# A change to a kernel

A Trainium2 kernel in raw Bass for eight cores. Each change is traced through the code before it is run; then its result is given, and at the end why.

## The inputs

From the reference program:

~~~python
D_MODEL = 1024
BATCH = 8
SEQ = 2048
DEPTH = 2
DEC_BATCH = 128
DEC_SEQ = 1
PAST_LEN = 16384
N_EVEN = (DEPTH + 1) // 2
N_ODD = DEPTH // 2
EPS = 1e-6
MEM_LEN = 256
X_HEADS = 4
X_HEAD_DIM = D_MODEL // X_HEADS
D_A = D_MODEL // 2
CONV_A_W = 31
D_B = D_MODEL // 2
POOL_WINDOWS = (2, 4, 8, 16)
MAX_POOL = 16
POOL_GROUP_DIM = D_B // len(POOL_WINDOWS)
D_C = D_MODEL // 2
C_HEADS = 4
C_HEAD_DIM = D_C // C_HEADS
CHUNK = 128
D_D = D_MODEL // 2
CONV_D_W = 3
D_FF = ((8 * D_MODEL + 3 * 256 - 1) // (3 * 256)) * 256
def setup_inputs(seed: int = 0) -> dict:
    key = jax.random.key(seed)
    ks = iter(jax.random.split(key, 40))
    f_in_even = 2 * D_A + D_B
    f_in_odd = 2 * D_C + 3 * D_D
    return {
        'x_prompt': _nrm(next(ks), (BATCH, SEQ, D_MODEL), 1.0),
        'x_sample': _nrm(next(ks), (DEC_BATCH, DEC_SEQ, D_MODEL), 1.0),
        'mem_prompt': _nrm(next(ks), (BATCH, MEM_LEN, D_MODEL), 1.0),
        'state_convA': _nrm(next(ks), (N_EVEN, DEC_BATCH, CONV_A_W - 1, D_A), 0.5),
        'state_poolB': _nrm(next(ks), (N_EVEN, DEC_BATCH, MAX_POOL - 1, D_B), 1.0),
        'state_convD': _nrm(next(ks), (N_ODD, DEC_BATCH, CONV_D_W - 1, D_D), 0.5),
        'cache_mem_k': _nrm(next(ks), (DEPTH, DEC_BATCH, MEM_LEN, X_HEADS, X_HEAD_DIM), 1.0),
        'cache_mem_v': _nrm(next(ks), (DEPTH, DEC_BATCH, MEM_LEN, X_HEADS, X_HEAD_DIM), 1.0),
        'norm_mix': 1.0 + _nrm(next(ks), (DEPTH, D_MODEL), 0.01),
        'norm_x': 1.0 + _nrm(next(ks), (DEPTH, D_MODEL), 0.01),
        'norm_ffn': 1.0 + _nrm(next(ks), (DEPTH, D_MODEL), 0.01),
        'norm_final': 1.0 + _nrm(next(ks), (D_MODEL,), 0.01),
        'w_in_even': _nrm(next(ks), (N_EVEN, D_MODEL, f_in_even), D_MODEL ** -0.5),
        'conv_a_w': _nrm(next(ks), (N_EVEN, CONV_A_W, D_A), CONV_A_W ** -0.5),
        'conv_a_b': _nrm(next(ks), (N_EVEN, D_A), 0.01),
        'ln_a_g': 1.0 + _nrm(next(ks), (N_EVEN, D_A), 0.01),
        'ln_a_b': _nrm(next(ks), (N_EVEN, D_A), 0.01),
        'pool_b_w': _nrm(next(ks), (N_EVEN, len(POOL_WINDOWS), POOL_GROUP_DIM, POOL_GROUP_DIM), POOL_GROUP_DIM ** -0.5),
        'pool_b_scale': 1.0 + _nrm(next(ks), (N_EVEN, D_B), 0.1),
        'w_out_even': _nrm(next(ks), (N_EVEN, D_A + D_B, D_MODEL), (D_A + D_B) ** -0.5),
        'w_in_odd': _nrm(next(ks), (N_ODD, D_MODEL, f_in_odd), D_MODEL ** -0.5),
        'ln_c_g': 1.0 + _nrm(next(ks), (N_ODD, D_C), 0.01),
        'ln_c_b': _nrm(next(ks), (N_ODD, D_C), 0.01),
        'ws_c': _nrm(next(ks), (N_ODD, C_HEADS, CHUNK, CHUNK), CHUNK ** -0.5),
        'bs_c': 1.0 + _nrm(next(ks), (N_ODD, C_HEADS, CHUNK), 0.01),
        'conv_d_w': _nrm(next(ks), (N_ODD, CONV_D_W, D_D), CONV_D_W ** -0.5),
        'w_out_odd': _nrm(next(ks), (N_ODD, D_C + D_D, D_MODEL), (D_C + D_D) ** -0.5),
        'wq_x': _nrm(next(ks), (DEPTH, D_MODEL, D_MODEL), D_MODEL ** -0.5),
        'wk_x': _nrm(next(ks), (DEPTH, D_MODEL, D_MODEL), D_MODEL ** -0.5),
        'wv_x': _nrm(next(ks), (DEPTH, D_MODEL, D_MODEL), D_MODEL ** -0.5),
        'wo_x': _nrm(next(ks), (DEPTH, D_MODEL, D_MODEL), D_MODEL ** -0.5),
        'w_gate': _nrm(next(ks), (DEPTH, D_MODEL, D_FF), D_MODEL ** -0.5),
        'w_up': _nrm(next(ks), (DEPTH, D_MODEL, D_FF), D_MODEL ** -0.5),
        'w_down': _nrm(next(ks), (DEPTH, D_FF, D_MODEL), D_FF ** -0.5),
    }
~~~

## The kernel

This version passes the check below. Parts that the changes do not touch are left out, as marked.

~~~python
import numpy as np
import concourse.bass as bass
import concourse.mybir as mybir
from concourse.bass_utils import run_bass_kernel_spmd
from contextlib import ExitStack
F32 = mybir.dt.float32
BF16 = mybir.dt.bfloat16
I32 = mybir.dt.int32
ALU = mybir.AluOpType
AF = mybir.ActivationFunctionType
AX = mybir.AxisListType
NCORE = 8
D = 1024
SEQ = 2048
NS = 16
DFF = 2816
EPS = 1e-6
S = "s"
PT4 = (0, 1, 2, 3)
G_MIX, G_X, G_FFN = 0, 16, 32
C_AB, C_LAG, C_LAB, C_PBS, C_LCG, C_LCB, C_DW, C_W30 = 56, 60, 64, 68, 72, 76, 80, 92
NPRM = 96
FFN = [((0, 2), (2, 2)), ((4, 3), (7, 3)), ((10, 3), (13, 3)), ((16, 3), (19, 3))]
UNITS = [(g, f, n) for g, us in enumerate(FFN) for f, n in us]
def g_first(g):
    return FFN[g][0][0]
def g_len(g):
    return sum(n for _, n in FFN[g])
# ... lines 29 to 35 stand in the diff
    "p_const", "p_raw", "p_wsf",
    "m_prm", "m_mem", "m_hist", "m_kv", "m_x", "m_rms", "m_even", "m_conv", "m_ln", "m_pool", "m_out", "m_tok", "m_kt",
    "m_q", "m_s", "m_pt", "m_o", "m_skt", "m_ss", "m_sp", "m_so", "m_sot", "m_g", "m_u", "m_d", "m_oddu", "m_v", "m_gate", "m_odd", "m_y", "m_kv1", "m_kt1",
    "a_mem", "a_stg", "a_x", "a_sq", "a_ln", "a_rstd", "a_sig", "a_zb", "a_cab", "a_csq", "a_lnt", "a_lny", "a_pooly", "a_tok", "a_kt",
    "a_q", "a_p", "a_pt", "a_o", "a_skt", "a_sexp", "a_sot", "a_silu", "a_u", "a_vr", "a_vs", "a_gc", "a_ysq", "a_yr", "a_kv1",
    "v_const", "v_prm", "v_hist", "v_h", "v_ht", "v_add", "v_zh", "v_za", "v_sconv", "v_lnt", "v_lny", "v_pool", "v_pooled", "v_zbh",
# ... lines 42 to 44 left out
class Table:
# ... lines 46 to 48 left out
        self.before = {}
        self.after = {}
# ... lines 51 to 57 left out
    def tick(self, kind, key, by=1, frees=None):
        self.n[kind] += by
        self.value[kind, key] = self.n[kind]
# ... lines 61 to 63 left out
    def land(self, kind, key):
        return self.tick(kind, key, 16)
    def bank(self, key, hold=False):
# ... lines 67 to 73 left out
        self.before[key] = self.last[b]
# ... lines 75 to 80 left out
class Engine:
# ... lines 82 to 85 left out
    def wait_ge(self, kind, key):
        self.wait_value(kind, self.t.value[kind, key] if self.e.real else self.t.value.get((kind, key), 1))
# ... lines 88 to 91 left out
    def bank(self, key, hold=False):
# ... lines 93 to 98 left out
    def then_inc(self, sem, by):
        return self
    def wait_ge(self, sem, v):
        return self
# ... lines 103 to 121 left out
def build_program():
# ... lines 123 to 127 left out
    x_p = din("x_p", [SEQ, D]); x_s = din("x_s", [NS, D]); mem = din("mem", [256, D])
# ... lines 129 to 144 left out
    with ExitStack() as es:
        T = Table()
# ... lines 147 to 150 left out
        hA = sbt("hA", [128, 8192], F32)
# ... lines 152 to 177 left out
        yS = sbt("yS", [128, 8, NS], BF16)
        rstdS = sbt("rstdS", [128, NS], F32)
        tS = sbt("tS", [128, 8, NS], F32)
        aS = [sbt("aS%d" % i, [128, 4, NS], F32) for i in range(4)]
# ... lines 182 to 187 left out
        slots = sbt("slots", [128, 12288], F32)
        WW = 11640
        W = sbt("W", [128, WW], F32)
        pb = [es.enter_context(nc.psum_tensor("pb%d" % i, [128, 512], F32)) for i in range(8)]
        def av(region, off, shape, dt):
            n = 1
            for s in shape[1:]:
                n *= s
            words = n if dt in (F32, I32) else (n + 1) // 2
            w0 = off // 4
            ap = region[0:shape[0], w0:w0 + words]
            if dt != F32:
                ap = ap.bitcast(dt)
            if len(shape) >= 3:
                names = "abcdef"[:len(shape) - 1]
                kw = {names[i]: shape[i + 1] for i in range(1, len(names))}
                ap = ap.rearrange("p (%s) -> p %s" % (" ".join(names), " ".join(names)), **kw)
            return ap
        def bf(b):
            return pb[b][:, :].bitcast(BF16)
        def bk(key):
            return pb[T.bank_of[key]]
        hT = [av(hA, 8192 * i, [128, 8, 512], BF16) for i in PT4]
        S3 = 16384
# ... lines 212 to 214 left out
        Win = av(slots, 0, [128, 8, 1536], BF16)
        Wout_e = av(slots, 24576, [128, 8, D], BF16)
        CW = av(slots, 40960, [128, 128, 32], BF16)
        ca = av(hA, S3, [128, 4, 512], F32)
        yTe = av(hA, S3 + 8192, [128, 8, 512], BF16)
# ... lines 220 to 223 left out
        za = av(W, 36080, [128, 4, 542], BF16)
        pooled = av(W, 40416, [128, 4, 512], BF16)
        csq = av(W, 40416, [128, 4, 512], BF16)
# ... lines 227 to 233 stand in the diff
        kvw = [av(x2w, 0, [128, 8, 512], BF16), av(x2w, 8192, [128, 8, 512], BF16), av(x3w, 4096, [128, 8, 512], BF16)]
        memT = av(x3w, 0, [128, 8, 256], BF16)
        stg = [av(x3w, 12288 + 2048 * i, [128, 512], F32) for i in range(2)]
        memB = av(x3w, 4096, [128, 2, D], BF16)
        xsS = av(W, 10368, [NS, D], F32)
# ... lines 239 to 243 left out
        sta = ktw[0:120, 0:1024].rearrange("p (j f) -> p j f", f=256)
        wrep = vpw[0:120, 0:256]
        stb = vpw[0:120, 256:768].rearrange("p (j f) -> p j f", f=256)
        mem1 = KT[:, :, :].rearrange("p a b -> p (a b)").rearrange("p (c f) -> p c f", f=D)
# ... lines 248 to 254 left out
        Wq = av(slots, 0, [128, 8, D], BF16)
        PT = av(slots, 16384, [128, 8, 512], BF16)
        oT = av(slots, 24576, [128, 8, 512], BF16)
        Wo = av(slots, 32768, [128, 8, D], BF16)
# ... lines 259 to 261 left out
        KV = [av(W, o, [128, 2, D], BF16) for o in (30720, 34816, 22528)]
        KTs = av(W, 22528, [128, 8, 256], BF16)
        q_tm = av(W, 26624, [NS, D], BF16)
# ... lines 265 to 275 left out
        bC = av(slots, 18432, [128, 512], F32)
        bsH = av(slots, 20480, [1, 512], BF16)
        bsL = av(slots, 21504, [1, 512], BF16)
        WD = [av(slots, 24576 + 12288 * i, [128, 8, 3, 256], BF16) for i in range(2)]
        Wout_o = av(hA, S3, [128, 8, D], BF16)
# ... lines 281 to 283 left out
        yTo = av(W, 22528, [128, 8, 512], BF16)
        gd = av(W, 30720, [128, 4, 514], F32)
        toko = [av(W, 38944 + 2048 * i, [128, 512], F32) for i in range(2)]
        gF = av(W, 30720, [128, D], F32)
        ys = [av(W, 35008, [128, D], F32), av(W, 39104, [128, D], F32), av(hA, 0, [128, D], F32), av(hA, 4096, [128, D], F32)]
        def hbuf(n, t):
            return hT[t] if n[:3] == "ffn" else hT[t % 2]
        def gcol(n):
            return {"mix0": G_MIX, "mix1": G_MIX + 8, "x0": G_X, "x1": G_X + 8, "ffn0": G_FFN, "ffn1": G_FFN + 8}[n]
        def x_ready(n, t):
            if n == "mix0":
                return "a_x", t
            o = {"x0": "m0", "ffn0": "a0", "x1": "m1", "ffn1": "a1"}.get(n)
# ... lines 297 to 310 left out
        def sp_prog(p):
            e = p.e
# ... lines 313 to 330 stand in the diff
            e.dma_start(out=o_sd[:, 0:1, :], in_=st_d[:, 1:2, :]).then_inc(*T.land("d_odd", "sd"))
            e.dma_start(out=ws00[:], in_=ws_c[0, :, 0, 0].partition_broadcast(128), allow_slow_non_contiguous=True).then_inc(*T.land("d_w00", 0))
            e.dma_start(out=bs0[:], in_=bs_c[0, :, 0].partition_broadcast(128), allow_slow_non_contiguous=True).then_inc(*T.land("d_w00", 1))
            for i, (key, dst, n) in enumerate((("sa", o_sa[:, 29, :], NS), ("sb", o_sb[:, 14, :], NS), ("pa", o_pa[:, :], 30), ("pb", o_pb[:, :], 15))):
                p.wait_ge("a_tok", key)
                e.dma_start(out=dst, in_=tok[i % 2][0:n, :]).then_inc(*T.land("d_otok%d" % (i % 2), key))
# ... lines 337 to 344 left out
            e.dma_start(out=wsf, in_=ws_c[0].rearrange("h i j -> i h j")).then_inc(*T.land("d_wsf", 0))
            e.dma_start(out=std, in_=st_d[:, :, :]).then_inc(*T.land("d_histd", 0))
            e.dma_start(out=wdrep, in_=conv_d_w[0, 0:2, :].partition_broadcast(NS)).then_inc(*T.land("d_histd", 1))
            e.dma_start(out=bsF, in_=bs_c[0].rearrange("h i -> (h i)").partition_broadcast(1)).then_inc(*T.land("d_bs", 0))
# ... lines 349 to 351 left out
            for i, (key, dst, n) in enumerate((("sc", o_sc[:, :], NS), ("sd", o_sd[:, 1, :], NS))):
                p.wait_ge("a_tok", key)
                e.dma_start(out=dst, in_=toko[i][0:n, :]).then_inc(*T.land("d_otok%d" % i, key))
# ... lines 355 to 357 left out
            e.dma_start(out=o_pd[:, :], in_=toko[0][0:2, :]).then_inc(*T.land("d_otok0", "pd"))
# ... lines 359 to 361 left out
            for t in PT4:
                sp_y(p, t)
# ... lines 364 to 377 stand in the diff
            if t:
                p.wait_ge("m_conv", (t - 1, c0 + 1))
# ... lines 380 to 385 left out
        def sp_hist(p, hf):
            cols = slice(256 * hf, 256 * hf + 256)
            if hf == 0:
                for s in (2, 3):
                    p.wait_ge("m_x", (3, s, 1))
            else:
                p.wait_ge("m_hist", ("b", 0))
            for j in range(4):
                p.e.dma_start(out=sta[:, j, :], in_=st_a[4 * j:4 * j + 4, :, cols].rearrange("n k f -> (n k) f")).then_inc(*T.land("d_hista", (hf, j)))
                p.e.dma_start(out=wrep[30 * j:30 * j + 30, :], in_=conv_a_w[0, 0:30, cols]).then_inc(*T.land("d_hista", (hf, 4 + j)))
            for j in range(2):
                p.e.dma_start(out=stb[:, j, :], in_=st_b[8 * j:8 * j + 8, :, cols].rearrange("n k f -> (n k) f")).then_inc(*T.land("d_histb", (hf, j)))
# ... lines 398 to 409 left out
        def pool_prog(p):
# ... lines 411 to 435 left out
            e.dma_start(out=poolw[:], in_=pool_b_w[0].rearrange("g c e -> c g e")).then_inc(*T.land("d_poolw", 0))
            e.dma_start(out=memB, in_=mem.rearrange("(c p) f -> p c f", p=128)).then_inc(*T.land("d_mem", 0))
# ... lines 438 to 458 left out
            p.wait_ge("d_wsf", 0)
# ... lines 460 to 472 left out
        def pool_w(p, dst, src, lo, hi, kind, key):
            src = src.rearrange("(k p) f -> p k f", p=128)
            for k0 in range(0, 8, 2):
                p.e.dma_start(out=dst[:, k0:k0 + 2, :], in_=src[:, k0:k0 + 2, lo:hi]).then_inc(*T.land(kind, key))
# ... lines 477 to 516 left out
        def pool_attn(p, l):
            if l == 0:
# ... lines 519 to 521 left out
                p.wait_ge("m_out", ("m0", 3, 7))
# ... lines 523 to 578 left out
        def pe_prog(p):
# ... lines 580 to 582 left out
            p.wait_ge("d_r1", C_W30)
            b = p.bank("prm")
            e.transpose(out=pb[b][:, 0:128], in_=R1, identity=ident_f[:]).then_inc(*T.tick("m_prm", "prm"))
            p.wait_ge("d_w4", 7)
# ... lines 587 to 589 left out
            pe_rms(p, "mix0", 0)
            p.wait_ge("d_xsmp", 0)
# ... lines 592 to 594 left out
            i.then_inc(*T.tick("m_x", S))
            pe_rms(p, "mix0", S)
# ... lines 597 to 599 left out
            pe_rms(p, "mix0", 1)
            pe_pool(p, 0)
            pe_conv(p, 0)
# ... lines 603 to 605 left out
            for t in (1, 2):
                pe_x(p, t + 1, (0, 1))
                pe_out(p, "m0", Wout_e, yTe, t - 1, (0, 4))
                pe_x(p, t + 1, (2, 3))
                pe_out(p, "m0", Wout_e, yTe, t - 1, (4, 8))
                pe_rms(p, "mix0", t + 1)
                if t == 1:
                    pe_kv(p, 2)
                pe_pool(p, t)
                pe_conv(p, t)
                pe_in(p, t + 1)
# ... lines 617 to 640 stand in the diff
            pe_v(p, 0)
            pe_u(p, 0)
            pe_chb(p, 0)
            pe_chb_sample(p)
            pe_ln(p, "c", S)
            for t in PT4:
                pe_gate(p, t)
                if t < 3:
                    pe_v(p, t + 1)
                    p.wait_ge("d_wodd", 0)
                    pe_out(p, "m1", Wout_o, yTo, t)
                    if t == 0:
                        pe_out_sample(p, "m1", Wout_o, yS)
                    pe_rms(p, *(("mix1", t + 2) if t < 2 else ("x1", 0)))
                    pe_u(p, t + 1)
                    pe_chb(p, t + 1)
                    if t == 0:
                        pe_rms(p, "x1", S)
                        pe_tok(p, "sc", lambda c: aS[1][:, c, :], NS, ("a_lny", ("c", S, 3)))
# ... lines 660 to 672 stand in the diff
                        kc = kq * 4 + k4
                        inst = e.transpose(out=pb[b][:, k4 * 128:(k4 + 1) * 128], in_=xs[i][:, kc * 128:(kc + 1) * 128], identity=ident_f[:])
                    inst.then_inc(*T.tick("m_x", (t, s, kq)))
        def pe_mem(p):
            p.wait_ge("v_const", "id")
            p.wait_ge("d_mem", 0)
# ... lines 679 to 683 left out
        def pe_rms(p, n, t):
            p.wait_ge("a_sq", (n, t))
            b = p.bank(("rms", n, t))
            if t == S:
                group(p, pb[b][:, 0:NS], [(ones_rms[:], hS[:, k, :]) for k in range(8)]).then_inc(*T.tick("m_rms", (n, t)))
            else:
                group(p, pb[b][:, :], [(ones_rms[:], hbuf(n, t)[:, k, :]) for k in range(8)]).then_inc(*T.tick("m_rms", (n, t)))
        def pe_hist(p, hf):
# ... lines 692 to 699 left out
            p.wait_ge("d_histb", (hf, 1))
# ... lines 701 to 778 left out
        def pe_conv(p, t):
            if t == 0:
                p.wait_ge("v_prm", "CW")
            for c in range(4):
                p.wait_ge("d_z4%d" % (c // 2), (t, 3, 3))
                b = p.bank(("conv", t, c))
                for q in range(8):
                    for j in range(4):
                        i = p.e.matmul(pb[b][32 * j:32 * j + 32, :], lhsT=CW[:, q * 16 + 4 * c + j, :], rhs=Z4[:, c, j, 4 * q:4 * q + 512], start=q == 0, stop=q == 7,
                                       tile_position=(0, 32 * j))
                i.then_inc(*T.tick("m_conv", (t, c)))
        def pe_pool(p, t):
            p.wait_ge("d_poolw", 0)
            for g in range(4):
                p.wait_ge("v_pooled", (t, g))
                b = p.bank(("pool", t, g))
                p.e.matmul(pb[b][:, :], lhsT=poolw[:, g, :], rhs=pooled[:, g, :], start=True, stop=True).then_inc(*T.tick("m_pool", (t, g)))
        def pe_pool_sample(p):
            p.wait_ge("v_pooled", S)
            b = p.bank("pools")
            for g in range(4):
                i = p.e.matmul(pb[b][:, g * NS:(g + 1) * NS], lhsT=poolw[:, g, :], rhs=bS[0][:, g, :], start=True, stop=True)
            i.then_inc(*T.tick("m_pool", S))
        def pe_ln(p, n, t):
            if t == S:
                p.wait_ge("a_csq", (n, S))
                b = p.bank(("lns", n))
                group(p, pb[b][:, 0:NS], [(ones_ln[:], bS[0][:, c, :]) for c in range(4)])
                group(p, pb[b][:, NS:2 * NS], [(ones_ln[:], bS[1][:, c, :]) for c in range(4)]).then_inc(*T.tick("m_ln", (n, S)))
                return
            p.wait_ge("a_csq", (t, 3))
            for k, src in (("lnm", yTe), ("lnq", csq)):
                b = p.bank((k, t))
                group(p, pb[b][:, :], [(ones_ln[:], src[:, c, :]) for c in range(4)]).then_inc(*T.tick("m_ln", (t, k)))
        def pe_out(p, n, w, src, t, part=(0, 8)):
            if part[0] == 0:
                if n == "m0":
                    p.wait_ge("d_wout", 0)
                    p.wait_ge("a_lny", (t, 3))
                    p.wait_ge("a_pooly", (t, 3))
                elif n == "m1":
                    p.wait_ge("v_yg", (t, 3))
                    p.wait_ge("v_dy", (t, 3))
                else:
                    p.wait_ge("a_o", (int(n[1]), t, 7))
            for oc in range(*part):
                b = p.bank(("out", n, t, oc))
                group(p, pb[b][:, :], [(w[:, kc, oc * 128:(oc + 1) * 128], src[:, kc, :]) for kc in range(8)]).then_inc(*T.tick("m_out", (n, t, oc)))
        def pe_out_sample(p, n, w, src):
            if n == "m0":
                p.wait_ge("a_lny", ("a", S, 3))
                p.wait_ge("a_pooly", S)
            elif n == "m1":
                p.wait_ge("v_dy", S)
            else:
                p.wait_ge("a_o", (int(n[1]), S))
            b = p.bank(("out", n, S))
            for oc in range(8):
                i = group(p, pb[b][:, oc * NS:(oc + 1) * NS], [(w[:, kc, oc * 128:(oc + 1) * 128], src[:, kc, :]) for kc in range(8)])
            i.then_inc(*T.tick("m_out", (n, S)))
        def pe_tok(p, key, srcs, nrow, after):
            p.wait_ge(*after)
            b = p.bank(("tok", key))
            for c in range(4):
                i = p.e.transpose(out=pb[b][0:nrow, c * 128:(c + 1) * 128], in_=srcs(c), identity=ident_f[:])
            i.then_inc(*T.tick("m_tok", key))
        def pe_q(p, l, t, lo, hi):
            if lo == 0:
# ... lines 847 to 853 stand in the diff
                tk = slice(s * 128, (s + 1) * 128)
                p.wait_ge("a_q", (l, t, 7))
# ... lines 856 to 874 left out
            def filler(t, part):
                if part < 2:
                    r = (4 * part, 4 * part + 4)
                    if t == 0:
                        mixer_out(r)
                    else:
                        if t == 1 and part == 0:
                            p.wait_ge("d_wo", l)
                        pe_out(p, "a%d" % l, Wo, oT, t - 1, r)
                elif t < 3:
                    pe_q(p, l, t + 1, *((0, 3), (3, 6), (6, 8))[part - 2])
# ... lines 886 to 894 stand in the diff
                scores(t, 0)
                scores(t, 1)
# ... lines 897 to 906 left out
                if t < 2:
                    pe_rms(p, "x%d" % l, t + 2)
                if t == 3:
                    pe_rms(p, "ffn%d" % l, 2)
# ... lines 911 to 919 left out
                elif t == 0:
# ... lines 921 to 924 left out
                if 0 < t < 3:
                    pe_rms(p, "ffn%d" % l, t - 1)
# ... lines 927 to 929 left out
            pe_out(p, "a%d" % l, Wo, oT, 3)
# ... lines 931 to 1014 left out
        def pe_down(p, l, g, t, part=(0, 8)):
# ... lines 1016 to 1101 left out
        def act_prog(p):
# ... lines 1103 to 1105 left out
            def rows(r0, src, n):
                e.dma_start(out=R1[r0:r0 + n, :], in_=src.rearrange("(c p) -> c p", p=128) if n <= 8 else src.rearrange("l (c p) -> (l c) p", p=128)).then_inc(*T.land("d_r1", r0))
# ... lines 1108 to 1111 left out
            for q in range(8):
                n = 4 if q < 7 else 3
                e.dma_start(out=R2[q * 16:(q + 1) * 16, 0:32 * n].rearrange("g (s c) -> g s c", c=32),
                            in_=conv_a_w[0, 4 * q:4 * q + n, :].rearrange("s (g c) -> g s c", c=32)).then_inc(*T.land("d_w4", q))
            act_x(p, 0, range(4))
            act_sq(p, "mix0", 0)
            p.wait_ge("p_const", "rms")
            act_rstd(p, "mix0", 0)
            p.wait_ge("m_x", S)
            e.activation(out=xS[:], in_=bk(("x", S))[:, 0:8 * NS].rearrange("p (a t) -> p a t", t=NS), func=AF.Copy).then_inc(*T.tick("a_x", S, frees=("x", S)))
            act_sq(p, "mix0", S)
            act_rstd(p, "mix0", S)
# ... lines 1124 to 1129 left out
            act_sq(p, "mix0", 1)
            act_rstd(p, "mix0", 1)
            act_pooly(p, 0)
            act_conv(p, 0)
# ... lines 1134 to 1136 left out
            for t in (1, 2):
                act_x(p, t + 1, (0, 1))
                act_x(p, t + 1, (2, 3))
                act_sq(p, "mix0", t + 1)
                act_rstd(p, "mix0", t + 1)
                if t == 1:
                    act_kv(p, 2)
                act_pooly(p, t)
                act_conv(p, t)
                act_in(p, t + 1)
                if t == 1:
                    act_in_sample(p)
# ... lines 1149 to 1169 stand in the diff
            act_u(p, 0)
            act_chb(p, 0)
            p.wait_ge("m_odd", S)
            e.activation(out=aS[3][:], in_=bk("chbs")[:, 0:64].rearrange("p (c t) -> p c t", t=NS), func=AF.Copy).then_inc(*T.tick("a_gc", S))
            act_ln_sample(p, "c", aS[1], lambda c: aS[1][:, c, :], AF.Identity, C_LCG, C_LCB, ("a_vs", "v"))
            for t in PT4:
                if t < 3:
                    act_v(p, t + 1)
                    act_sq(p, *(("mix1", t + 2) if t < 2 else ("x1", 0)))
                    act_rstd(p, *(("mix1", t + 2) if t < 2 else ("x1", 0)))
                    act_u(p, t + 1)
                    act_chb(p, t + 1)
                    if t == 0:
                        act_sq(p, "x1", S)
                        act_rstd(p, "x1", S)
                        act_tok(p, "sc", toko[0], NS)
                        act_tok(p, "sd", toko[1], NS)
# ... lines 1187 to 1193 stand in the diff
                for mc in range(2):
                    p.wait_ge("d_stg%d" % mc, (3, mc))
            for s in blocks:
                for kq in range(2):
                    p.wait_ge("m_x", (t, s, kq))
                    p.e.activation(out=xT[t][:, kq * 4:kq * 4 + 4, s * 128:(s + 1) * 128], in_=bk(("x", t, s, kq))[:, :].rearrange("p (a t) -> p a t", t=128), func=AF.Copy).then_inc(
                        *T.tick("a_x", t, frees=("x", t, s, kq)))
        def act_sq(p, n, t):
            p.wait_ge(*x_ready(n, t))
            if t == S:
                if p.norm_s is not None:
                    p.wait_ge("v_h", (p.norm_s, S))
                p.e.activation(out=hS[:], in_=xS[:], func=AF.Square).then_inc(*T.tick("a_sq", (n, S)))
                return
            after = h_free(n, t)
            if after is not None:
                p.wait_ge(*after)
            if n[:3] == "ffn" and t == 3:
                p.wait_ge("v_act", (int(n[3]), 1, 0))
            p.e.activation(out=hbuf(n, t), in_=xT[t][:], func=AF.Square).then_inc(*T.tick("a_sq", (n, t)))
        def act_rstd(p, n, t):
            r = rstdS[:] if t == S else rstd
            b = bk(("rms", n, t))
            p.wait_ge("m_rms", (n, t))
            if t == S:
                p.norm_s = n
            else:
                if p.norm is not None:
                    p.wait_ge("v_h", p.norm)
                p.norm = (n, t)
            p.e.activation(out=r, in_=b[:, 0:NS] if t == S else b[:, :], func=AF.Ln, bias=eps_t[:, 0:1], scale=1.0).then_inc(*T.tick("a_ln", (n, t), frees=("rms", n, t)))
            p.wait_ge("a_ln", (n, t))
            p.e.activation(out=r, in_=r, func=AF.Exp, scale=-0.5).then_inc(*T.tick("a_rstd", (n, t)))
# ... lines 1227 to 1235 left out
        def act_kt(p):
            p.wait_ge("m_hist", ("b", 1))
            for mc in range(2):
                p.wait_ge("m_kt", 0)
                p.e.activation(out=KT[:, :, mc * 128:(mc + 1) * 128], in_=bf(T.bank_of["kt", mc]).rearrange("p (a t) -> p a t", t=128), func=AF.Copy).then_inc(
                    *T.tick("a_kt", 0, frees=("kt", mc)))
# ... lines 1242 to 1256 left out
        def act_in(p, t):
            e = p.e
            for c in range(4):
                p.wait_ge("m_even", (t, c, "g"))
                if c or t:
                    p.wait_ge("v_za", (t, c - 1) if c else (t - 1, 3))
# ... lines 1263 to 1266 left out
                if c == 1 and t:
                    act_ln(p, t - 1)
            if t:
                act_lny(p, t - 1)
        def act_in_sample(p):
            b = bk("evs")
            p.wait_ge("m_even", S)
            p.e.activation(out=aS[2][:], in_=b[:, 64:128].rearrange("p (c t) -> p c t", t=NS), func=AF.Sigmoid).then_inc(*T.tick("a_sig", S))
            p.e.activation(out=aS[0][:], in_=b[:, 128:192].rearrange("p (c t) -> p c t", t=NS), func=AF.Copy).then_inc(*T.tick("a_zb", S, frees="evs"))
        def act_conv(p, t):
            e = p.e
            for c in range(4):
                b = bk(("conv", t, c))
                p.wait_ge("m_conv", (t, c))
                if t:
                    p.wait_ge("a_lny", (t - 1, 3))
                bias = prm[:, C_AB + c:C_AB + c + 1]
                e.activation(out=ca[:, c, :], in_=b[:, :], func=AF.Identity, bias=bias, scale=1.0).then_inc(*T.tick("a_cab", (t, c, "f"), frees=("conv", t, c)))
                e.activation(out=yTe[:, c, :], in_=b[:, :], func=AF.Identity, bias=bias, scale=1.0).then_inc(*T.tick("a_cab", (t, c), frees=("conv", t, c)))
                e.activation(out=csq[:, c, :], in_=b[:, :], func=AF.Square, bias=bias, scale=1.0).then_inc(*T.tick("a_csq", (t, c), frees=("conv", t, c)))
        def act_pooly(p, t):
            for g in range(4):
                p.wait_ge("m_pool", (t, g))
                p.e.activation(out=yTe[:, 4 + g, :], in_=bk(("pool", t, g))[:, :], func=AF.Identity, scale=prm[:, C_PBS + g:C_PBS + g + 1]).then_inc(
                    *T.tick("a_pooly", (t, g), frees=("pool", t, g)))
        def act_ln(p, t):
            e = p.e
            p.wait_ge("m_ln", (t, "lnq"))
            if t:
                p.wait_ge("v_lny", (t - 1, 3))
            b = bk(("lnm", t))
            e.activation(out=tmp1, in_=b[:, :], func=AF.Square).then_inc(*T.tick("a_lnt", (t, "m2")))
            e.activation(out=tmp2, in_=b[:, :], func=AF.Copy).then_inc(*T.tick("a_lnt", (t, "mu"), frees=("lnm", t)))
            p.wait_ge("v_lnt", t)
# ... lines 1301 to 1308 stand in the diff
                p.e.activation(out=yTe[:, c, :], in_=ca[:, c, :], func=AF.Silu, scale=prm[:, C_LAG + c:C_LAG + c + 1], bias=prm[:, C_LAB + c:C_LAB + c + 1]).then_inc(
                    *T.tick("a_lny", (t, c)))
        def act_ln_sample(p, n, src, dst, func, gcol_, bcol, after):
# ... lines 1312 to 1327 left out
        def act_tok(p, key, stage, nrow, after=None):
            p.wait_ge("m_tok", key)
            if after is not None:
                p.wait_ge(*after)
            p.e.activation(out=stage[0:nrow, :], in_=bk(("tok", key))[0:nrow, :], func=AF.Copy).then_inc(*T.tick("a_tok", key, frees=("tok", key)))
        def act_q(p, l, t, lo, hi):
            for fc in range(lo, hi):
                p.wait_ge("m_q", (l, t, fc))
# ... lines 1336 to 1342 stand in the diff
                r = s % 2
                p.wait_ge("v_max", (l, t, s))
                if s >= 2 or t:
                    p.wait_ge("v_pn", (l, t, s - 2) if s >= 2 else (l, t - 1, s + 2))
                elif l:
                    p.wait_ge("d_ov0", 0)
                else:
                    p.wait_ge("d_otok0", "pa")
                    p.wait_ge("d_otok1", "pb")
# ... lines 1352 to 1358 left out
            def filler(t, part):
                if part >= 2:
                    if t < 3:
# ... lines 1362 to 1373 stand in the diff
                next(sample, None)
                transposed(t, 0)
# ... lines 1376 to 1378 left out
                if norm is not None:
                    act_sq(p, *norm)
# ... lines 1381 to 1384 left out
                if norm is not None:
                    act_rstd(p, *norm)
# ... lines 1387 to 1391 left out
                if 0 < t < 3:
                    act_sq(p, "ffn%d" % l, t - 1)
# ... lines 1394 to 1397 left out
                if 0 < t < 3:
                    act_rstd(p, "ffn%d" % l, t - 1)
# ... lines 1400 to 1404 left out
            act_sq(p, "ffn%d" % l, 3)
            act_rstd(p, "ffn%d" % l, 3)
# ... lines 1407 to 1443 left out
        def act_silu(p, l, f, t):
# ... lines 1445 to 1450 left out
            p.e.activation(out=silu_buf(p), in_=bk(("g", l, f, t))[:, :], func=AF.Silu).then_inc(*T.tick("a_silu", (l, f, t), frees=("g", l, f, t)))
            p.before.append((l, f, t))
        def act_silu_sample(p, l, u):
# ... lines 1454 to 1457 left out
            p.e.activation(out=sgS[:, 0:n, :], in_=bk(("gus", l, u))[:, 0:n * NS].rearrange("p (c t) -> p c t", t=NS), func=AF.Silu).then_inc(*T.tick("a_silu", (l, u, S)))
# ... lines 1459 to 1479 left out
        def act_y(p):
            e = p.e
            def rstd_y(i):
# ... lines 1483 to 1488 left out
                e.activation(out=m[0:n, 3:4], in_=m[0:n, 2:3], func=AF.Ln, bias=eps_t[0:n, 0:1], scale=1.0 / D).then_inc(*T.tick("a_yr", (t, s, "ln")))
# ... lines 1490 to 1507 left out
        def act_uv_sample(p):
            b = bk("uvs")
            p.wait_ge("m_oddu", S)
            p.e.activation(out=aS[0][:], in_=b[:, 0:64].rearrange("p (c t) -> p c t", t=NS), func=AF.Copy).then_inc(*T.tick("a_vs", "u"))
            p.e.activation(out=aS[1][:], in_=b[:, 64:128].rearrange("p (c t) -> p c t", t=NS), func=AF.Copy).then_inc(*T.tick("a_vs", "v", frees="uvs"))
# ... lines 1513 to 1531 left out
        def dve_prog(p):
# ... lines 1533 to 1535 left out
            e.tensor_tensor(out=mask32, in0=ident_f[:, 0:32], in1=ident_f[:, 32:64], op=ALU.add).then_inc(*T.tick("v_const", "m1"))
# ... lines 1537 to 1539 left out
            p.wait_ge("m_prm", "prm")
            e.tensor_copy(out=prm[:], in_=bk("prm")[:, 0:NPRM]).then_inc(*T.tick("v_prm", "prm", frees="prm"))
            p.wait_ge("v_prm", "prm")
# ... lines 1543 to 1549 stand in the diff
            p.wait_ge("p_const", "all")
            e.tensor_copy(out=invc[:], in_=ii).then_inc(*T.tick("v_const", "ii"))
            p.wait_ge("v_const", "ii")
# ... lines 1553 to 1556 left out
            dve_h(p, "mix0", 1)
            dve_in(p, 1)
            for t in (1, 2):
                dve_out(p, "m0", t - 1)
                dve_h(p, "mix0", t + 1)
# ... lines 1562 to 1579 stand in the diff
            p.wait_ge("d_bs", 0)
            p.wait_ge("m_u", (0, len(UNITS) - 1, S))
            e.tensor_copy(out=bsH, in_=bsF).then_inc(*T.tick("v_const", "bsH"))
# ... lines 1583 to 1587 left out
            p.wait_ge("d_w00", 1)
# ... lines 1589 to 1592 left out
            for t in PT4:
                for h in range(4):
                    p.wait_ge("m_gate", (t, h))
                    p.wait_ge("a_u", (t, h))
                    e.tensor_tensor(out=yTo[:, h, :], in0=u_sb[:, h, :], in1=bk(("gate", t, h))[:, :], op=ALU.mult).then_inc(*T.tick("v_yg", (t, h), frees=("gate", t, h)))
                if t < 3:
                    dve_v(p, t + 1)
                    dve_out(p, "m1", t)
                    if t == 0:
                        dve_out_sample(p, "m1")
                    dve_h(p, *(("mix1", t + 2) if t < 2 else ("x1", 0)))
                    dve_chb(p, t + 1)
                    if t == 0:
                        dve_h(p, "x1", S)
            dve_h(p, "x1", 1)
            dve_attn(p, 1)
            dve_ffn(p, 1)
        def dve_h(p, n, t):
            e = p.e
            p.wait_ge("a_rstd", (n, t))
            g0 = gcol(n)
            if t == S:
                e.tensor_tensor(out=tS[:], in0=xS[:], in1=rstdS[:].unsqueeze(1).to_broadcast([128, 8, NS]), op=ALU.mult).then_inc(*T.tick("v_ht", n))
                p.wait_ge("v_ht", n)
                e.tensor_tensor(out=hS[:], in0=tS[:], in1=prm[:, g0:g0 + 8].unsqueeze(2).to_broadcast([128, 8, NS]), op=ALU.mult).then_inc(
                    *T.tick("v_h", (n, S)))
                return
            dst = hbuf(n, t)
            for k in range(8):
                i = e.scalar_tensor_tensor(out=dst[:, k, :], in0=xT[t][:, k, :], scalar=prm[:, g0 + k:g0 + k + 1], in1=rstd, op0=ALU.mult, op1=ALU.mult)
            i.then_inc(*T.tick("v_h", (n, t)))
        def dve_out(p, n, t, part=(0, 8)):
            for oc in range(*part):
                p.wait_ge("m_out", (n, t, oc))
                p.e.tensor_tensor(out=xT[t][:, oc, :], in0=xT[t][:, oc, :], in1=bk(("out", n, t, oc))[:, :], op=ALU.add).then_inc(
                    *T.tick("v_add", (n, t), frees=("out", n, t, oc)))
# ... lines 1629 to 1632 left out
        def dve_in(p, t):
# ... lines 1634 to 1640 left out
            for c in range(4):
# ... lines 1642 to 1645 left out
                e.tensor_tensor(out=za[:, c, 30:542], in0=b[:, :], in1=tmp0, op=ALU.mult).then_inc(*T.tick("v_za", (t, c), frees=("ev", t, c, "a")))
# ... lines 1647 to 1654 left out
            p.wait_ge("v_za", (t, 3))
# ... lines 1656 to 1662 left out
        def dve_lnvar(p, t):
            p.wait_ge("a_lnt", (t, "m2"))
            p.e.tensor_tensor(out=tmp1, in0=bk(("lnq", t))[:, :], in1=tmp1, op=ALU.subtract).then_inc(*T.tick("v_lnt", t, frees=("lnq", t)))
# ... lines 1666 to 1671 left out
        def dve_pool(p, t, g):
# ... lines 1673 to 1689 left out
            if t == 0:
                n = win - 1
                i.then_inc(*T.tick("v_pool", (t, g, "p")))
                e.tensor_tensor(out=aS[2][:, 0, 0:n], in0=cur[:, 15:15 + n], in1=invc[:, 0:n], op=ALU.mult).then_inc(*T.tick("v_pool", (t, g, "f")))
# ... lines 1694 to 1696 left out
        def dve_hist(p, hf):
            e = p.e
            cs = slice(2 * hf, 2 * hf + 2)
            p.wait_ge("d_hista", (hf, 7))
# ... lines 1701 to 1706 left out
        def dve_side(p):
# ... lines 1708 to 1717 left out
            p.wait_ge("d_histd", 1)
# ... lines 1719 to 1726 left out
            e.tensor_copy(out=histD[:], in_=bk("histD")[:, 0:64].rearrange("p (c t) -> p c t", t=NS)).then_inc(*T.tick("v_hist", "D", frees="histD"))
            yield
        def dve_in_sample(p):
# ... lines 1730 to 1732 left out
            e.tensor_tensor(out=aS[1][:], in0=b[:, 0:64].rearrange("p (c t) -> p c t", t=NS), in1=aS[2][:], op=ALU.mult).then_inc(*T.tick("v_za", S, frees="evs"))
            p.wait_ge("v_za", S)
            e.tensor_tensor(out=aS[3][:], in0=aS[1][:], in1=prm[:, C_W30:C_W30 + 4].unsqueeze(2).to_broadcast([128, 4, NS]), op=ALU.mult).then_inc(*T.tick("v_sconv", "w"))
        def dve_sconv(p):
            p.wait_ge("v_sconv", "w")
            p.wait_ge("v_hist", ("B", 1))
            p.e.tensor_tensor(out=aS[3][:], in0=aS[3][:], in1=histA[:], op=ALU.add).then_inc(*T.tick("v_sconv", S))
# ... lines 1740 to 1747 left out
        def dve_pool_sample(p):
            e = p.e
            p.wait_ge("m_ln", ("a", S))
            p.wait_ge("a_zb", S)
            e.tensor_tensor(out=aS[2][:], in0=histB[:], in1=aS[0][:], op=ALU.add).then_inc(*T.tick("v_pool", S))
            p.wait_ge("v_pool", S)
            for g in range(4):
                i = e.scalar_tensor_tensor(out=bS[0][:, g, :], in0=aS[2][:, g, :], scalar=1.0 / (2 << g), in1=aS[0][:, g, :], op0=ALU.mult, op1=ALU.subtract)
            i.then_inc(*T.tick("v_pooled", S))
# ... lines 1757 to 1828 left out
        def dve_attn_sample(p, l):
# ... lines 1830 to 1832 left out
            else:
                p.wait_ge("d_otok0", "pd")
                p.wait_ge("d_otok1", "sd")
# ... lines 1836 to 1881 left out
        def dve_down(p, l, g, t, part=(0, 8)):
# ... lines 1883 to 1974 left out
        def dve_chb(p, t):
# ... lines 1976 to 1980 left out
            for c in range(4):
# ... lines 1982 to 1992 left out
                e.tensor_tensor(out=yTo[:, 4 + c, :], in0=tmp1, in1=bk(("od", t, c, "b"))[:, :], op=ALU.mult).then_inc(*T.tick("v_dy", (t, c), frees=("od", t, c, "b")))
# ... lines 1994 to 1996 left out
        def dve_odd_sample(p):
# ... lines 1998 to 2000 left out
            e.tensor_tensor(out=aS[2][:], in0=aS[3][:], in1=b[:, 64:128].rearrange("p (c t) -> p c t", t=NS), op=ALU.mult).then_inc(*T.tick("v_gd", S))
            p.wait_ge("v_gd", S)
            e.tensor_tensor(out=tS[:, 4:8, :], in0=aS[2][:], in1=prm[:, C_DW + 8:C_DW + 12].unsqueeze(2).to_broadcast([128, 4, NS]), op=ALU.mult).then_inc(*T.tick("v_dc", S))
# ... lines 2004 to 2006 left out
            e.tensor_tensor(out=yS[:, 4:8, :], in0=tS[:, 4:8, :], in1=b[:, 128:192].rearrange("p (c t) -> p c t", t=NS), op=ALU.mult).then_inc(*T.tick("v_dy", "sd", frees="chbs"))
            dve_ln_sample(p, "c", aS[1])
            p.wait_ge("a_lny", ("c", S, 3))
            e.tensor_tensor(out=tS[:, 0:4, :], in0=aS[1][:], in1=ws00[:].unsqueeze(2).to_broadcast([128, 4, NS]), op=ALU.mult).then_inc(*T.tick("v_sg", 0))
# ... lines 2011 to 2013 left out
            e.tensor_tensor(out=yS[:, 0:4, :], in0=aS[0][:], in1=tS[:, 0:4, :], op=ALU.mult).then_inc(*T.tick("v_dy", S))
# ... lines 2015 to 2019 left out
        T.sem = {k: es.enter_context(nc.semaphore(k)) for k in SEMS}
# ... lines 2021 to 2080 left out
~~~

## The check

Each version is built for the chip and then run in the instruction-level simulator with its race detector on. The run must end, and the outputs must be finite and agree with the reference within bounds. A version can fail by a data race, a semaphore race, a deadlock, NaN or inf, wrong values, a read of memory that it has not written, or a refusal by the build. The simulator fills memory that was never written with NaN and refuses most reads of bytes that still belong to an earlier tile.

## Change 1, to the kernel above

~~~diff
--- before.py
+++ after.py
@@ -29,7 +29,7 @@
 KVH = [(0, 0), (0, 1), (1, 0), (1, 1)]
 KVBUF = (0, 1, 2, 2)
 SEMS = [
-    "d_r1", "d_w4", "d_mem", "d_wsf", "d_bs", "d_w00", "d_poolw", "d_hista", "d_histb", "d_histd", "d_xs0", "d_xs1", "d_xs2", "d_xs3", "d_xsmp",
+    "d_r1", "d_w4", "d_mem", "d_wsf", "d_bs", "d_w00", "d_poolw", "d_hista", "d_histb", "d_histd", "d_xs0", "d_xs1", "d_xs2", "d_xs3", "d_xs4", "d_xsmp",
     "d_win0", "d_win1", "d_wout", "d_kvw0", "d_kvw1", "d_kvw2", "d_stg0", "d_stg1", "d_kre", "d_vre", "d_z40", "d_z41", "d_mem1", "d_kvq0", "d_kvq1", "d_stg2", "d_wq", "d_wo",
     "d_kv0", "d_kv1", "d_kv2", "d_gu0", "d_gu1", "d_dn0", "d_dn1", "d_oc", "d_od0", "d_od1", "d_wodd", "d_gc",
     "d_otok0", "d_otok1", "d_ov0", "d_oy0", "d_oy1", "d_oy2", "d_oy3", "d_gf", "d_odd",
@@ -227,7 +227,7 @@
         tmp2 = av(W, 44512, [128, 512], F32)
         ktw = KT[:, :, :].rearrange("p a b -> p (a b)").bitcast(F32)
         vpw = Vp[:, :, :].rearrange("p a b -> p (a b)").bitcast(F32)
-        xs = [ktw, vpw, av(slots, 40960, [128, D], F32), av(slots, 45056, [128, D], F32)]
+        xs = [ktw, vpw] + [av(hA, o, [128, D], F32) for o in (S3, S3 + 4096, S3 + 8192, S3 + 12288, 8192, 12288)]
         tok = [av(W, 14336 + 2048 * i, [128, 512], F32) for i in range(2)]
         x2w = xT[2][:, :, :].rearrange("p a b -> p (a b)")
         x3w = xT[3][:, :, :].rearrange("p a b -> p (a b)")
@@ -313,18 +313,21 @@
             for s in range(4):
                 sp_x(p, 0, s)
             e.dma_start(out=xsS, in_=x_s[:, :]).then_inc(*T.land("d_xsmp", 0))
+            p.wait_ge("d_win0", 2)
+            for s in range(4):
+                sp_x(p, 1, s)
             for t in PT4:
-                if t < 3:
-                    sp_x(p, t + 1, 0)
-                    sp_x(p, t + 1, 1)
-                else:
+                if t == 3:
                     sp_hist(p, 0)
                 for half in range(2):
                     sp_z4(p, t, half)
-                if t < 3:
+                if 0 < t < 3:
                     sp_x(p, t + 1, 2)
                     sp_x(p, t + 1, 3)
-                else:
+                if t < 2:
+                    sp_x(p, t + 2, 0)
+                    sp_x(p, t + 2, 1)
+                if t == 3:
                     sp_hist(p, 1)
             e.dma_start(out=o_sa[:, 0:29, :], in_=st_a[:, 1:30, :]).then_inc(*T.land("d_odd", "sa"))
             e.dma_start(out=o_sb[:, 0:14, :], in_=st_b[:, 1:15, :]).then_inc(*T.land("d_odd", "sb"))
@@ -364,14 +367,16 @@
             for kind in ("d_stg0", "d_stg1", "d_stg2", "d_otok0", "d_otok1", "d_ov0", "d_oy0", "d_oy1", "d_oy2", "d_oy3", "d_odd"):
                 p.wait_value(kind, T.n[kind])
         def xbuf(t, s):
-            return s if t == 0 else s % 2
+            return 4 * t + s if t < 2 else s % 2
+        def xsem(t, s):
+            return "d_xs%d" % (2 + t if t < 2 else s % 2)
         def sp_x(p, t, s):
             i = xbuf(t, s)
-            if s >= 2 and t:
-                p.wait_ge("m_x", (t, s - 2, 1))
-            elif t:
-                p.wait_ge("m_x", (t - 1, s if t == 1 else s + 2, 1))
-            p.e.dma_start(out=xs[i], in_=x_p[t * 512 + s * 128:t * 512 + (s + 1) * 128, :]).then_inc(*T.land("d_xs%d" % i, (t, s)))
+            if t == 2 and s < 2:
+                p.wait_ge("m_x", (0, s, 1))
+            elif t > 1:
+                p.wait_ge("m_x", (t, s - 2, 1) if s >= 2 else (t - 1, s + 2, 1))
+            p.e.dma_start(out=xs[i], in_=x_p[t * 512 + s * 128:t * 512 + (s + 1) * 128, :]).then_inc(*T.land(xsem(t, s), (t, s)))
         def sp_z4(p, t, half):
             c0 = 2 * half
             p.wait_ge("v_za", (t, c0 + 1))
@@ -617,24 +622,27 @@
                 if t == 1:
                     pe_in_sample(p)
                     pe_kv(p, 3)
+            pe_rms(p, "x0", 0)
+            pe_out(p, "m0", Wout_e, yTe, 2)
             pe_hist(p, 0)
-            pe_rms(p, "x0", 0)
-            pe_out(p, "m0", Wout_e, yTe, 2, (0, 4))
+            pe_pool(p, 3)
+            pe_conv(p, 3)
             pe_hist(p, 1)
-            pe_out(p, "m0", Wout_e, yTe, 2, (4, 8))
+            pe_rms(p, "x0", 1)
+            pe_tok(p, "sa", lambda c: aS[1][:, c, :], NS, ("v_za", S))
             pe_ln(p, "a", S)
-            pe_pool(p, 3)
-            pe_pool_sample(p)
-            pe_conv(p, 3)
-            pe_rms(p, "x0", 1)
-            pe_out_sample(p, "m0", Wout_e, yS)
-            pe_rms(p, "x0", S)
-            pe_tok(p, "sa", lambda c: aS[1][:, c, :], NS, ("v_za", S))
             pe_tok(p, "sb", lambda c: aS[0][:, c, :], NS, ("a_zb", S))
             pe_tok(p, "pa", lambda c: zaP[:, c, :], 30, ("v_zh", 3))
             pe_tok(p, "pb", lambda c: zb[:, c, 512:527], 15, ("a_zb", (3, 3)))
+            pe_pool_sample(p)
+            p.wait_ge("d_wq", 0)
+            pe_q(p, 0, 0, 0, 3)
+            pe_out_sample(p, "m0", Wout_e, yS)
+            pe_ln(p, "a", 3)
+            pe_q(p, 0, 0, 3, 5)
             pe_kt(p)
-            pe_attn(p, 0, lambda part: pe_out(p, "m0", Wout_e, yTe, 3, part), lambda: pe_ln(p, "a", 3))
+            pe_rms(p, "x0", S)
+            pe_attn(p, 0, lambda part: pe_out(p, "m0", Wout_e, yTe, 3, part))
             pe_ffn(p, 0)
             p.wait_ge("d_oc", 0)
             pe_uv_sample(p)
@@ -660,13 +668,13 @@
                         pe_tok(p, "sd", lambda c: aS[2][:, c, :], NS, ("v_gd", S))
             pe_rms(p, "x1", 1)
             pe_tok(p, "pd", lambda c: gd[:, c, 512:514], 2, ("v_gd", (3, 3)))
-            pe_attn(p, 1, lambda part: pe_out(p, "m1", Wout_o, yTo, 3, part), lambda: None)
+            pe_attn(p, 1, lambda part: pe_out(p, "m1", Wout_o, yTo, 3, part))
             pe_ffn(p, 1)
         def pe_x(p, t, blocks):
             e = p.e
             for s in blocks:
                 i = xbuf(t, s)
-                p.wait_ge("d_xs%d" % i, (t, s))
+                p.wait_ge(xsem(t, s), (t, s if t > 1 else 3))
                 for kq in range(2):
                     b = p.bank(("x", t, s, kq))
                     for k4 in range(4):
@@ -847,7 +855,7 @@
                 p.wait_ge("v_h", ("x%d" % l, t))
             for fc in range(lo, hi):
                 proj(p, ("q", l, t, fc), lambda kc: Wq[:, kc, fc * 128:(fc + 1) * 128], hT[t % 2]).then_inc(*T.tick("m_q", (l, t, fc)))
-        def pe_attn(p, l, mixer_out, ln_last):
+        def pe_attn(p, l, mixer_out):
             e = p.e
             sample = pe_attn_sample(p, l)
             def scores(t, s):
@@ -886,9 +894,7 @@
                 else:
                     pe_gu(p, l, 0, part - 2)
             p.wait_ge("d_wq", l)
-            pe_q(p, l, 0, 0, 3)
-            ln_last()
-            pe_q(p, l, 0, 3, 8)
+            pe_q(p, l, 0, 5 if l == 0 else 0, 8)
             p.wait_ge("v_h", ("x%d" % l, S))
             proj_sample(p, ("qs", l), [lambda kc, f0=f0: Wq[:, kc, f0:f0 + 128] for f0 in range(0, 1024, 128)]).then_inc(*T.tick("m_q", (l, S)))
             for t in PT4:
@@ -1149,21 +1155,27 @@
                     act_kv(p, 3)
             act_sq(p, "x0", 0)
             act_rstd(p, "x0", 0)
+            act_pooly(p, 3)
+            act_conv(p, 3)
+            act_sq(p, "x0", 1)
+            act_rstd(p, "x0", 1)
+            act_tok(p, "sa", tok[0], NS)
             act_ln_sample(p, "a", aS[3], lambda c: yS[:, c, :], AF.Silu, C_LAG, C_LAB, ("v_sconv", S))
-            act_pooly(p, 3)
+            act_tok(p, "sb", tok[1], NS)
+            act_tok(p, "pa", tok[0], 30, ("d_otok0", "sa"))
+            act_tok(p, "pb", tok[1], 15, ("d_otok1", "sb"))
             p.wait_ge("m_pool", S)
             for g in range(4):
                 i = e.activation(out=yS[:, 4 + g, :], in_=bk("pools")[:, g * NS:(g + 1) * NS], func=AF.Identity, scale=prm[:, C_PBS + g:C_PBS + g + 1])
             i.then_inc(*T.tick("a_pooly", S, frees="pools"))
-            act_conv(p, 3)
-            act_sq(p, "x0", 1)
-            act_rstd(p, "x0", 1)
+            act_q(p, 0, 0, 0, 3)
             act_sq(p, "x0", S)
+            act_ln(p, 3)
+            act_q(p, 0, 0, 3, 5)
+            act_kt(p)
             act_rstd(p, "x0", S)
-            for i, (key, n) in enumerate((("sa", NS), ("sb", NS), ("pa", 30), ("pb", 15))):
-                act_tok(p, key, tok[i % 2], n, (None, None, ("d_otok0", "sa"), ("d_otok1", "sb"))[i])
-            act_kt(p)
-            act_attn(p, 0, lambda: act_ln(p, 3))
+            act_lny(p, 3)
+            act_attn(p, 0)
             act_ffn(p, 0)
             act_uv_sample(p)
             act_v(p, 0)
@@ -1187,7 +1199,7 @@
             act_sq(p, "x1", 1)
             act_rstd(p, "x1", 1)
             act_tok(p, "pd", toko[0], 2, ("d_otok0", "sc"))
-            act_attn(p, 1, lambda: None)
+            act_attn(p, 1)
             act_ffn(p, 1)
         def act_x(p, t, blocks):
             if t == 3:
@@ -1301,8 +1313,6 @@
             e.activation(out=tmp1, in_=tmp1, func=AF.Ln, bias=eps_t[:, 0:1], scale=1.0).then_inc(*T.tick("a_lnt", (t, "ln")))
             p.wait_ge("a_lnt", (t, "ln"))
             e.activation(out=tmp1, in_=tmp1, func=AF.Exp, scale=-0.5).then_inc(*T.tick("a_lnt", (t, "rs")))
-            if t == 3:
-                act_lny(p, t)
         def act_lny(p, t):
             for c in range(4):
                 p.wait_ge("v_lny", (t, c))
@@ -1336,7 +1346,7 @@
                 if l and t == 0 and fc == 0:
                     p.wait_ge("v_yg", (3, 3))
                 p.e.activation(out=qT[:, fc, :], in_=bk(("q", l, t, fc))[:, :], func=AF.Identity, scale=0.0625).then_inc(*T.tick("a_q", (l, t, fc), frees=("q", l, t, fc)))
-        def act_attn(p, l, ln_last):
+        def act_attn(p, l):
             e = p.e
             sample = act_attn_sample(p, l)
             def probs(t, s):
@@ -1362,12 +1372,10 @@
                         act_q(p, l, t + 1, *((0, 3), (3, 6), (6, 8))[part - 2])
                     else:
                         act_silu(p, l, 0, part - 2)
-            act_q(p, l, 0, 0, 3)
-            act_q(p, l, 0, 3, 8)
+            act_q(p, l, 0, 5 if l == 0 else 0, 8)
             p.wait_ge("m_q", (l, S))
             e.activation(out=qS[:], in_=bk(("qs", l))[:, 0:8 * NS].rearrange("p (a t) -> p a t", t=NS), func=AF.Identity, scale=0.0625).then_inc(
                 *T.tick("a_q", (l, S), frees=("qs", l)))
-            ln_last()
             for t in PT4:
                 probs(t, 0)
                 probs(t, 1)
@@ -1543,7 +1551,6 @@
             dve_h(p, "mix0", 0)
             p.wait_ge("m_prm", "w4")
             p.wait_ge("v_const", "m3")
-            p.wait_ge("m_x", (0, 3, 1))
             e.tensor_tensor(out=CW, in0=bk("w4")[:, 0:128].unsqueeze(2).to_broadcast([128, 128, 32]), in1=mask32.unsqueeze(1).to_broadcast([128, 128, 32]),
                             op=ALU.mult).then_inc(*T.tick("v_prm", "CW", frees="w4"))
             dve_h(p, "mix0", S)
@@ -1562,18 +1569,17 @@
                 dve_in(p, t + 1)
                 if t == 1:
                     dve_in_sample(p)
+            dve_h(p, "x0", 0)
+            dve_out(p, "m0", 2)
             dve_hist(p, 0)
-            dve_h(p, "x0", 0)
-            dve_out(p, "m0", 2, (0, 4))
             dve_hist(p, 1)
             dve_sconv(p)
-            dve_out(p, "m0", 2, (4, 8))
+            dve_h(p, "x0", 1)
             dve_ln_sample(p, "a", aS[3])
             dve_pool_sample(p)
-            dve_h(p, "x0", 1)
             dve_out_sample(p, "m0")
+            dve_lnvar(p, 3)
             dve_h(p, "x0", S)
-            dve_lnvar(p, 3)
             dve_lny(p, 3, range(4))
             dve_attn(p, 0)
             dve_ffn(p, 0)
~~~

### Trace

1. Hunks in order.
- SEMS gains `d_xs4`.
- `xs` becomes eight buffers: `ktw`, `vpw` and six in `hA`. The two in `slots` go.
- SP: `p.wait_ge("d_win0", 2)`, then all of tile 1; tiles 2 and 3 are rescheduled around `sp_z4`.
- `xbuf`, `xsem`, `sp_x`: new index, semaphore and waits.
- PE tail: `pe_rms`, `pe_out`, `pe_hist`, `pe_pool`, `pe_conv`, tokens, `pe_q` 0 to 5, `pe_ln`, `pe_kt` reordered.
- `pe_x`: waits `xsem`, block 3 for tiles 0 and 1.
- `pe_attn`, `act_attn`: `ln_last` gone; query columns start at 5 for l=0.
- ACT tail reordered; `act_lny(p, 3)` leaves `act_ln`.
- DVE: the wait on `m_x (0,3,1)` before `CW` goes; tail reordered.

2. Buffers. `S3` is 16384, so `xs[2]` to `xs[5]` start at 16384, 20480, 24576 and 28672, each 4096 bytes, ending at 32768, exactly the 8192 fp32 words of `hA`. `xs[6]` and `xs[7]` cover 8192 to 16384. `ca` is 16384 to 24576, `yTe` 24576 to 32768, `hT[1]` 8192 to 16384. `xbuf` gives 0..3 for t=0, 4..7 for t=1, and 0 or 1 afterwards, so every index exists.

3. Does a later write to those bytes overtake a transpose? `act_sq(p, "mix0", 1)` writes `hT[1]` after `x_ready` gives `"a_x", 1`, whose last value needs every `m_x (1,s,kq)`. So `xs[6]`, `xs[7]` are spent. `act_pooly(p, 0)` writes `yTe[:, 4+g]` and `act_conv(p, 0)` writes `ca` and `yTe`, both later on ACT than that same wait. `xs[2]` to `xs[5]` are spent as well. `act_sq` for mix0 tile 0 writes only bytes 0 to 8192. The placements of `R1`, `R2`, `ii` and `mask32` are left out; nothing printed puts them in `hA`.

4. Semaphores. t=0: four DMAs on `d_xs2`; `pe_x` waits key (0,3), value 64, the total. The Trainium skill warns that two in-flight DMAs on one semaphore can fill an intermediate count; here the full sum is awaited, so no partial count is used. t=1 is the same on `d_xs3`. For t=2 and 3, `d_xs0` takes (2,0)=16, (2,2)=32, (3,0)=48, (3,2)=64. `sp_x(2,2)` waits `m_x (2,0,1)`, which itself followed 16; `sp_x(3,0)` waits `m_x (2,2,1)`. One DMA is in flight on each. `d_xs4` is never used, hence harmless.

5. Reuse of `xs[0]`, `xs[1]`. `sp_x(2,0)` waits `(0,0,1)` and `sp_x(2,1)` waits `(0,1,1)`, the only earlier readers. `sp_hist(0)` still waits `m_x (3,2,1)` and `(3,3,1)` before `sta` and `wrep`. The ordering holds.

6. Can SP block in its new order?
- Trip t=0: z4(0), then (2,0), (2,1), needing only tile 0 transposes.
- Trip t=1: z4(1) waits `v_za (1,·)` from `dve_in(p, 1)`, placed before DVE's loop, and `m_conv (0,·)`, also before PE's loop. Then (2,2) waits `m_x (2,0,1)`, the first PE action of the loop, and (3,0) waits `m_x (2,2,1)`, before `pe_conv(p, 1)`.
- Trip t=2: z4(2) needs `pe_in(2)` at the end of PE's t=1, whose operands do not need tile 3. Then (3,2), (3,3).
- Trip t=3: hist, z4(3), hist.

No cycle appears. Key 2 of `d_win0` and the Win loads are left out; the name is in SEMS, but the key cannot be confirmed from print.

7. `CW` is bytes 40960 to 49152 of `slots`, exactly where the two old `xs` lived. The removed wait guarded only that reuse; the new buffers are elsewhere. `m_prm "w4"` and `m3` stay.

8. Tail, first half. PE: rms x0 0, eight outs, hist 0, pool 3, conv 3, hist 1, rms x0 1. DVE: h, out 2, hist 0, hist 1, sconv, h x0 1. ACT: sq and rstd, pooly 3, conv 3, sq and rstd of tile 1. Does `act_pooly(p, 3)` overwrite `yTe` under out 2? It waits `m_pool (3,g)`, issued behind all eight outs, and the skill's TensorE page says matmuls complete in program order. `csq` shares bytes with `pooled`; `act_conv` waits `m_conv`, behind the pool matmuls. hist 1 needs `sp_hist(1)`, which needs `m_hist ("b",0)` and z4(3); neither needs anything later. `act_rstd` tile 1 waits `v_h ("x0",0)`, DVE's first tail action.

9. Second half. `act_tok "sa"` needs PE's transpose, placed before `pe_ln(p, "a", S)`; that needs `a_csq` from the following `act_ln_sample`. After it come sb, pa, pb, where pa waits `d_otok0 sa`, which SP issues once `a_tok sa` arrives. SP's pa and pb stores need `a_tok` from that same ACT stretch, in the same order. `pe_pool_sample` needs `v_pooled S`, after DVE's sample norm. Then q 0..2, out sample, `dve_out_sample`, `act_sq S`. `pe_ln(p, "a", 3)` feeds `act_ln(p, 3)`, which waits `v_lnt 3`; DVE now runs `dve_lnvar` before `dve_h S`, so ACT gets through to q 3..4, kt and `act_rstd S`, which releases `dve_h S`, then `dve_lny` and `act_lny`. The old DVE order, h S before lnvar, would have cycled here; the diff swapped it.

10. `act_lny` was removed from `act_ln` for t=3; the new direct call precedes `act_attn`, so `mixer_out`, which waits `a_lny (3,3)`, is fed. `yTe` is overwritten only after `m_ln (3,"lnq")`, awaited in `act_ln`. Columns 0..2, 3..4 and 5..7 cover all eight queries on both engines; l=1 starts at 0.

11. Banks, if handed out in rotation over eight (the allocator is left out): from rms x0 1 the sequence is rms, sa, lns, sb, pa, pb, pools, q0; q1, q2, outS, lnm, lnq, q3, q4, kt0; kt1, rmsS, q5, q6, q7, qs. q3 needs pb freed, q6 needs `a_lnt mu`, q7 needs `v_lnt 3`. Each release stands earlier on its engine than what waits for it.

12. Moved accesses: `act_q` 0..4 now precedes `pe_kt`. Does `qT` cover `pe_kt`'s source? Both placements are left out. Against `tmp1`, `tmp2` and `ca`, the former code already wrote `qT` before `act_ln`. The Wq load behind `d_wq` is also unseen; PE now waits for it before out sample and kt.

13. Weighing. Every printed ordering closes. The riskiest new access is the tile 1 load into `hA`, closed by `act_sq` waiting `("a_x", 1)` ahead of `act_pooly(p, 0)`. Residual risk is in the unseen placement of start-up scratch and of `qT` (a race), and in what the Wq load waits for (a deadlock). The forecast is a pass.

Verdict before the run: it passes the check (chance of passing: 75 in 100).

### Result

The version passed the check.

## Why change 1 passed

A near version deadlocked:

~~~text
DeadlockException: Deadlock detected!
simulate(): machine quiescent with 5 timeline(s) still parked — deadlock:
  Core 0: PE waits for DVE, DVE waits for PE.
  Core 0: PE is stuck at I-1929 (EventSemaphore, just before kernel.py:808): v_pooled (Sem232) is 16 and must be >= 17. DVE I-16296 (TensorScalarPtr, kernel.py:1762) would add 1, but comes 6 instructions after I-16290, where DVE is stuck.
  Core 0: DVE is stuck at I-16290 (EventSemaphore, just before kernel.py:1759): m_ln (Sem166) is 6 and must be >= 7. PE I-2109 (Matmult, kernel.py:582) would add 1, but comes 180 instructions after I-1929, where PE is stuck; 3 more instructions would add to it.
[cut]
~~~

From that version to this one:

~~~diff
--- before.py
+++ after.py
@@ -627,5 +627,4 @@
             pe_hist(p, 0)
             pe_pool(p, 3)
-            pe_pool_sample(p)
             pe_conv(p, 3)
             pe_hist(p, 1)
@@ -636,4 +635,5 @@
             pe_tok(p, "pa", lambda c: zaP[:, c, :], 30, ("v_zh", 3))
             pe_tok(p, "pb", lambda c: zb[:, c, 512:527], 15, ("a_zb", (3, 3)))
+            pe_pool_sample(p)
             p.wait_ge("d_wq", 0)
             pe_q(p, 0, 0, 0, 3)
@@ -1157,8 +1157,4 @@
             act_rstd(p, "x0", 0)
             act_pooly(p, 3)
-            p.wait_ge("m_pool", S)
-            for g in range(4):
-                i = e.activation(out=yS[:, 4 + g, :], in_=bk("pools")[:, g * NS:(g + 1) * NS], func=AF.Identity, scale=prm[:, C_PBS + g:C_PBS + g + 1])
-            i.then_inc(*T.tick("a_pooly", S, frees="pools"))
             act_conv(p, 3)
             act_sq(p, "x0", 1)
@@ -1169,4 +1165,8 @@
             act_tok(p, "pa", tok[0], 30, ("d_otok0", "sa"))
             act_tok(p, "pb", tok[1], 15, ("d_otok1", "sb"))
+            p.wait_ge("m_pool", S)
+            for g in range(4):
+                i = e.activation(out=yS[:, 4 + g, :], in_=bk("pools")[:, g * NS:(g + 1) * NS], func=AF.Identity, scale=prm[:, C_PBS + g:C_PBS + g + 1])
+            i.then_inc(*T.tick("a_pooly", S, frees="pools"))
             act_q(p, 0, 0, 0, 3)
             act_sq(p, "x0", S)
@@ -1175,4 +1175,5 @@
             act_kt(p)
             act_rstd(p, "x0", S)
+            act_lny(p, 3)
             act_attn(p, 0)
             act_ffn(p, 0)
@@ -1313,6 +1314,4 @@
             p.wait_ge("a_lnt", (t, "ln"))
             e.activation(out=tmp1, in_=tmp1, func=AF.Exp, scale=-0.5).then_inc(*T.tick("a_lnt", (t, "rs")))
-            if t == 3:
-                act_lny(p, t)
         def act_lny(p, t):
             for c in range(4):
@@ -1574,9 +1573,9 @@
             dve_out(p, "m0", 2)
             dve_hist(p, 0)
-            dve_pool_sample(p)
             dve_hist(p, 1)
             dve_sconv(p)
             dve_h(p, "x0", 1)
             dve_ln_sample(p, "a", aS[3])
+            dve_pool_sample(p)
             dve_out_sample(p, "m0")
             dve_lnvar(p, 3)
~~~

The weakest place is the sample pooling loop between PE and DVE. `pe_pool_sample` waits `v_pooled` S. That count comes from `dve_pool_sample`, which first executes `p.wait_ge("m_ln", ("a", S))`, and that count comes from PE's `pe_ln(p, "a", S)`. PE's queue must therefore hold the norm before the pooling matmuls. The passing version does: `pe_ln(p, "a", S)` precedes the moved `pe_pool_sample(p)`, and on DVE `dve_ln_sample(p, "a", aS[3])` precedes `dve_pool_sample(p)`.

The near version had both calls earlier. PE parked at `v_pooled` 16 of 17 (four tiles of four counts), DVE at `m_ln` 6 of 7 (three tiles of two), and the message puts PE's seventh `m_ln` 180 instructions after its own wait.

ACT's `p.wait_ge("m_pool", S)` had to move as well. Left ahead of `act_conv(p, 3)`, it would hold back `act_ln_sample`, from which `pe_ln` gets `a_csq`; not run.

By the printed code the near version held another cycle, which its run did not reach: `act_lny` inside `act_ln(p, 3)` waits `v_lny`. DVE's `dve_lny` stands after `dve_h(p, "x0", S)`, which waits for the later `act_rstd(p, "x0", S)`. Calling `act_lny(p, 3)` after that rstd removes it.

The rule comes from the code and the message: a queue parked on a wait cannot reach its own later increment.

On a chip. No chip run of this version is shown, and a pass in the simulator leaves that open.

The trace in hindsight. The forecast was right. Step 9 decided it: it put `pe_ln(p, "a", S)` and DVE's sample norm ahead of the sample pooling, and showed why `dve_lnvar` must precede `dve_h` S. It did not quote the `m_ln ("a", S)` wait inside `dve_pool_sample`, the edge on which the near version stuck. Step 10 found the new place of `act_lny`, without the cycle that it avoids. Step 13 ranked the `hA` loads as riskiest, while the near run broke on queue order.

Step 11 rested on a guessed bank rotation. Steps 3, 6 and 12 leaned on left-out scratch, `qT` placement and Wq and Win loads. The pass settles for this simulator run that none of these raced or deadlocked; it does not confirm the rotation.

To carry over. When calls are reordered on several engines' in-order queues, open each moved helper, list its waits, and check that every wait's increment stands earlier on its own queue than anything depending on that wait. Here a wait inside `dve_pool_sample` fixed where PE's pooling could go.
